# A change to a kernel

A Trainium2 kernel in raw Bass. Each change is traced through the code before it is run; then its result is given, and at the end why.

## The inputs

From the reference program:

~~~python
D_MODEL = 1024
BATCH = 1
SEQ = 512
DEPTH = 4
N_MIXERS = 3
N_FOX_LAYERS = (DEPTH + 2) // 3
N_GLA_LAYERS = (DEPTH + 1) // 3
N_GDN_LAYERS = DEPTH // 3
RMS_EPS = 1e-6
FOX_HEADS = 8
FOX_HEAD_DIM = D_MODEL // FOX_HEADS
FOX_WIDTH = FOX_HEADS * FOX_HEAD_DIM
FOX_BLOCK = 128
FOX_FGATE_BIAS = 3.0
FOX_IN_DIM = 4 * FOX_WIDTH + FOX_HEADS
GLA_HEADS = 4
GLA_KEY_DIM = D_MODEL // 2 // GLA_HEADS
GLA_VAL_DIM = D_MODEL // GLA_HEADS
GLA_WIDTH = GLA_HEADS * GLA_VAL_DIM
GLA_RANK = 16
GLA_TAU = 16.0
GLA_CHUNK = 64
GLA_IN_DIM = 2 * GLA_HEADS * GLA_KEY_DIM + 2 * GLA_WIDTH + GLA_RANK
GDN_QK_HEADS = 4
GDN_V_HEADS = 8
GDN_HEAD_DIM = D_MODEL // GDN_V_HEADS
GDN_WIDTH = GDN_V_HEADS * GDN_HEAD_DIM
GDN_CONV = 4
GDN_CHUNK = 64
GDN_CONV_DIM = 2 * GDN_QK_HEADS * GDN_HEAD_DIM + GDN_WIDTH
GDN_IN_DIM = GDN_CONV_DIM + GDN_WIDTH + 2 * GDN_V_HEADS
DEPTH_2 = 2
CHUNK = 64
Q_BLOCK = 128
N_MIXERS_2 = 2
ATTN_HEADS = 8
ATTN_HEAD_DIM = 64
ROPE_DIM = ATTN_HEAD_DIM // 4
def setup_inputs(seed=0):
    out = dict(first_inputs(seed))
    for name, value in second_inputs(seed + 1).items():
        if name != "x":
            out[name + "_2"] = value
    return out
def setup_inputs(seed=0):
    import zlib
    import numpy as np
    out = dict(_drawn_inputs(seed))
    spreads = {}
    factors = {'fox_q_gain': 8.0,
     'fox_k_gain': 8.0,
     'gla_o_gain': 3.705,
     'gdn_o_gain': 5.068,
     'attn_lambda_q1_2': 171.264,
     'attn_lambda_q2_2': 8.0,
     'attn_lambda_k2_2': 8.0,
     'attn_subln_g_2': 126.862,
     'attn_lambda_k1_2': 8.0}
    for name, (base, spread) in spreads.items():
        noise = np.random.default_rng([zlib.crc32(name.encode()), seed]).standard_normal(out[name].shape)
        drawn = base * np.exp(spread * noise) if base else spread * noise
        out[name] = jnp.asarray(drawn.astype(out[name].dtype))
    for name, factor in factors.items():
        out[name] = (out[name] * factor).astype(out[name].dtype)
    return out
~~~

## The kernel

This version passes the check below. Parts that the changes do not touch are left out, as marked.

~~~python
from contextlib import ExitStack
import concourse.bass as bass
import numpy as np
from concourse import mybir
F32 = mybir.dt.float32
F32R = mybir.dt.float32r
BF16 = mybir.dt.bfloat16
ALU = mybir.AluOpType
ACT = mybir.ActivationFunctionType
AX = mybir.AxisListType.X
P = 128
SEQ = 512
D = 1024
TT = SEQ // P
KT = D // P
COLS = 512
HALF = 4
D_FF = 2816
FT = D_FF // P
FOX_HEADS = 8
# ... lines 21 to 24 left out
ATTN_HEADS = 8
CHUNK = 64
RMS_EPS = 1e-6
LN_EPS = 1e-5
# ... lines 29 to 34 left out
DVE_STEPS = (1, 4, 7, 9, 11, 14, 17)
LAST_STEP = 17
BUILD_TURNS = 5
# ... lines 38 to 43 stand in the diff
    steps = []
    for c in range(2, 16):
        steps += [(c, 0), (c, 1)]
# ... lines 47 to 56 left out
def rotary_tables():
    half = 8
# ... lines 59 to 73 left out
def plan(layers):
    stages = []
    at = dict(pair=0, full=0, filled=0, act=0, dve=0, gated=0, small=0, loads=0, rms=0, roots=0,
              squares=0, norms=0, added=0, mixer={})
    def stage(kind, pairs=0, panels=0, full=0, filled=0, act=0, dve=0, gated=0,
              small=0, loads=0, rms=0, roots=0, squares=0, norms=0, added=0, **more):
        st = dict(kind=kind, panels=panels, n_full=full, n_act=act, n_dve=dve, **{k: at[k] for k in at if k != "mixer"})
        st.update(more)
        st["nth"] = at["mixer"].get(kind, 0)
        at["mixer"][kind] = st["nth"] + 1
        before = stages[-1] if stages else None
        st["free0"] = (st["act"], st["dve"])
        if before and before["kind"] in ("project", "ffn_up") and kind in ("project", "ffn_up", "join"):
            st["free0"] = (st["act"] - before["n_act"] // before["panels"], st["dve"] - before["n_dve"] // before["panels"])
        st["after_fill"] = [s["kind"] for s in stages if s["kind"] not in ("prep", "loads")][-1:] in (["fill"], ["join"])
        st["mixer"] = [s["kind"] for s in stages if s["kind"] not in ("prep", "loads")][-1:] in (
            [["fox"], ["gla"], ["gdn"], ["attn"]])
        earlier = [s["norm"] for s in stages if "norm" in s]
        st["source"] = "xn" if earlier[-1:] == ["rms"] else "x"
        stages.append(st)
        for key, n in (("pair", pairs), ("full", full), ("filled", filled), ("act", act), ("dve", dve),
                       ("gated", gated), ("small", small), ("loads", loads), ("rms", rms),
                       ("roots", roots), ("squares", squares), ("norms", norms), ("added", added)):
            at[key] += n
    def fill(norm, which=0):
        stage("fill", filled=8, dve=8, norm=norm, which=which, rms=int(norm == "rms"),
              roots=TT * (norm != "plain"), last=False)
    def join(weights, layer, keep, norm, which, last=False):
# ... lines 102 to 108 stand in the diff
        plain = layers[n + 1] == "attn"
        join(weights, layer, 1.0, "plain" if plain else "rms", n + 1)
    def loads(n):
        if n < len(layers) and layers[n] in PREP_LOADS:
            stage("loads", layer_kind=layers[n], layer=layers[:n].count(layers[n]), loads=PREP_LOADS[layers[n]])
    def project(weights, layer, col, panels, rows, by, to, gated=0, sides=()):
        stage("project", pairs=panels, panels=panels, full=3 * panels, weights=weights, layer=layer, col=col,
              rows=rows, by=by, to=to, sides=sides, nth_layer=0, act=4 * panels * (by == "act"), dve=4 * panels * (by == "dve"), gated=gated)
    n_fox = n_ffn = 0
    loads(0)
    for n, name in enumerate(layers):
# ... lines 120 to 134 left out
        if name == "gdn":
            stage("prep", layer_kind="gdn", layer=0, small=1)
            project("gdn_w_in", 0, 0, 4, False, "dve", "conv", sides=(None, "gdn logits", "gdn turned", "gdn sums"))
            stage("gdn", layer=0, pairs=2, full=6, gated=KT, squares=16, norms=2, roots=2)
            loads(n + 1)
            mixed(n, "gdn_w_out", 0)
        if name == "attn":
# ... lines 142 to 149 stand in the diff
            project("conv_w_in_2", 0, D, 2, False, "act", "copy A")
            project("conv_w_in_2", 0, 2 * D, 2, False, "dve", "gated conv")
            project("conv_w_in_2", 0, 0, 2, False, "dve", "gate G", gated=KT)
            join("conv_w_out_2", 0, ALPHA, "ln1", n_ffn)
# ... lines 154 to 160 left out
def six_mixer_stack(nc, t, out):
# ... lines 162 to 164 left out
    with ctx:
        base = -(-nc.sbuf_base // 64) * 64
        KB = 1024
        def sb(name, offset_kb, shape, dt=F32):
            return nc.alloc_sbuf_tensor_at(name, shape, dt, offset=base + int(offset_kb * KB))
        raw = sb("weights_raw", 0, [P, 2, HALF, COLS])
        w_hi = sb("weights_high", 16, [P, 2, HALF, COLS], F32R)
# ... lines 172 to 176 left out
        buf_b = sb("B", 112, [P, 8, SEQ])
        buf_c = sb("C", 128, [P, 8, SEQ])
        buf_d = sb("D", 144, [P, 8, SEQ])
        c_rows = buf_c[:].rearrange("p (t c) n -> p t (c n)", t=TT)
        g_hi = sb("gated_high", 160, [P, KT, SEQ], F32R)
        g_lo = sb("gated_low", 176, [P, KT, SEQ], F32R)
# ... lines 183 to 189 left out
        C0 = 200
        N_CONSTS = 8
        ident = sb("identity", C0, [P, P])
# ... lines 193 to 199 left out
        soft = sb("softmax_statistics", C0 + 2.875, [P, 32])
# ... lines 201 to 204 left out
        cols = sb("columns", C0 + 4.5, [P, 96])
        vec = sb("vectors", C0 + 4.875, [P, 64])
        logf = sb("log_forget", 118, [P, SEQ])
        logf_e = sb("log_forget_part", 120, [P, SEQ])
# ... lines 209 to 220 stand in the diff
        lam_rows = sb("lambda_vectors", C0 + 5.375, [P, 4, 64])
        lam_work = sb("lambda_work", C0 + 6.375, [P, 64])
        low_rank = sb("gate_low_rank", 160, [P, SEQ])
# ... lines 224 to 248 left out
        selector = sb("row_selector", 192, [P, 16, P])
        gated_conv = sb("gated_convolution", 198, [P, SEQ])
        q_t = sb("queries", 160, [P, FOX_HEADS, SEQ])
        k_t = sb("keys", 176, [P, FOX_HEADS, SEQ])
# ... lines 253 to 259 left out
        cum_split = sb("cumulated_high_and_low", 196, [P, SEQ], F32R)
        def norm_scratch(name, offset_kb):
# ... lines 262 to 268 stand in the diff
        bank = [ctx.enter_context(nc.psum_tensor(f"bank{n}", [P, SEQ], F32)) for n in range(8)]
        def sem(name):
# ... lines 271 to 278 left out
        dve_freed = sem("banks_freed_by_dve")
# ... lines 280 to 290 left out
        gated_raw = sem("gated_raw_done")
        gated_high = sem("gated_high_done")
        gated_low = sem("gated_low_done")
# ... lines 294 to 303 left out
        rows_r = sem("norm_rows_done")
        fox = {n: sem("fox_" + n) for n in (
            "consts", "logits", "log", "cum_rows", "cum_split", "squares", "sums", "rows", "rows_turned", "q_taken", "k_taken",
# ... lines 307 to 314 stand in the diff
            "inner_full", "inner", "out_full", "out_taken", "update", "state", "z_taken", "spread")}
        gdn = {n: sem("gdn_" + n) for n in (
            "silu", "rows", "turned", "logits", "logs", "g", "sums", "columns", "exps", "factors", "spread", "qk_ready", "keys_full",
            "keys_rows", "z_taken", "values_full", "values_rows", "selector", "norm_spread")}
# ... lines 319 to 331 left out
        def prep_loads(st):
            kind, layer = st["layer_kind"], st["layer"]
# ... lines 334 to 357 left out
        def gated_tile(st, h):
            if st["kind"] == "project":
                return gated_conv
            if st["kind"] == "fox":
                return fox_gated[:, h % 2]
            n = "gdn out" if st["kind"] == "gdn" else st["kind"]
            return scratch_at[n]["gated" if h % 2 == 0 else "gated_second"]
# ... lines 365 to 371 left out
        def wait_bank(eng, st, j, b):
            if b < 3:
                eng.wait_ge(bank_full, st["full"] + 3 * j + b + 1)
            else:
                eng.wait_ge(w_used[1], st["pair"] + j + 1)
        block = ctx.enter_context(nc.Block())
        @block.sync
        def _(sp):
            for tt in range(TT):
                sp.dma_start(x[:, tt], t["x"][0, tt * P:tt * P + P]).then_inc(x_loaded[tt], 16)
            def load_slot(pair, odd, parts):
                if not (isinstance(pair, int) and pair == 0):
                    sp.wait_ge(w_split, 8 * pair - 4 + 4 * odd)
                for dst, src in parts:
                    sp.dma_start(raw[:, odd][dst], src).then_inc(w_loaded[odd], 16)
            for st in stages:
                if st["kind"] == "project":
# ... lines 389 to 395 left out
                    panel(st["pair"], slice(st["col"], st["col"] + COLS))
                    if st["panels"] > 2:
                        with sp.Fori(1, st["panels"]) as j:
# ... lines 399 to 406 stand in the diff
                                ((slice(None), slice(2 * m, 2 * m + 2)),
                                 w[:, HALF * odd + 2 * m:HALF * odd + 2 * m + 2, col:col + COLS]) for m in range(2)])
                if st["kind"] == "ffn_up":
                    half = COLS // 2
# ... lines 411 to 434 left out
        def _(pool):
            pool.memset(ident[:], 0.0).then_inc(pool_step, 1)
# ... lines 437 to 467 left out
        def _(pe):
            pe.wait_ge(consts, N_CONSTS)
            def all_free(st):
                for s, n in ((act_freed, st["act"]), (dve_freed, st["dve"])):
                    if n:
                        pe.wait_ge(s, n)
# ... lines 474 to 619 left out
            def piece(pair, b, odd, dst, rows):
                for k in range(HALF):
                    if b == 0:
                        pe.wait_ge(w_split, 8 * pair + 4 * odd + k + 1)
                    kt = HALF * odd + k
                    if rows:
                        sides = [v[:, kt, b * P:b * P + P] for v in (xt_hi, xt_lo)], [v[:, odd, k] for v in (w_hi, w_lo)]
                    else:
                        sides = [v[:, odd, k, b * P:b * P + P] for v in (w_hi, w_lo)], [v[:, kt] for v in (xt_hi, xt_lo)]
                    ins = three(dst[:], *sides, kt == 0, kt == KT - 1)
                if b == 3:
                    ins.then_inc(w_used[odd], 1)
                elif odd:
                    ins.then_inc(bank_full, 1)
            def norm_sums(st, rows, n_rows, dst, base=0, norm=0):
                squares = scratch(st, norm)["squares"]
                for k, row in enumerate(rows):
                    pe.wait_ge(squares_done, st["squares"] + base + k + 1)
                    ins = pe.matmul(dst[0:n_rows], pick[:, 15 - row:15 - row + n_rows], squares[:, k % 2],
                                    start=k == 0, stop=k == len(rows) - 1)
                    ins.then_inc(squares_used, 1)
            def spread(st, n, counter, freed, n_rows, dst, norm=0):
                if n >= 4:
                    pe.wait_ge(gated_raw, st["gated"] + freed(n))
                pe.matmul(dst[:], selector[0:n_rows, n], scratch(st, norm)["reciprocals"][0:n_rows], start=True, stop=True).then_inc(counter, 1)
            for st in stages:
# ... lines 646 to 653 left out
                if kind == "join":
                    slots, n_slots = st["slots"], len(st["slots"])
                    hi, lo = (h_hi, h_lo) if st["up"] else (g_hi, g_lo)
                    def slot_is_split(n):
                        k0, k = slots[n]
                        if st["up"]:
                            pe.wait_ge(h_low, FT * st["layer"] + k0 + k)
                        else:
                            pe.wait_ge(gated_low, st["gated"] - KT + k0 + k)
                    def add_slot(n, b, opens=False):
# ... lines 664 to 667 left out
                        for j, m in order:
                            if opens:
                                pe.wait_ge(w_split, 8 * (st["pair"] + n // 2) + 4 * (n % 2) + 2 * m + j + 1)
                            first, last = n == 0 and m == 0, n == n_slots - 1 and m == k - 1
# ... lines 672 to 676 left out
                    for n in range(n_slots - 2):
                        slot_is_split(n)
                        order = (2, 3, 0, 1) if st["up"] and n == 0 else range(TT)
                        for m, b in enumerate(order):
                            if n == 0 and m == 0:
                                for s, v in zip((act_freed, dve_freed), st["free0"]):
                                    if v:
                                        pe.wait_ge(s, v)
# ... lines 685 to 690 stand in the diff
                                    pe.wait_ge(gated_raw, st["gated"])
                            ins = add_slot(n, b, m == 0)
                        ins.then_inc(w_used[n % 2], 1)
# ... lines 694 to 710 left out
                if kind == "fox":
                    def rows_pair(p, half):
                        at, tiles = 8 * (st["pair"] + p), (2 * half, 2 * half + 1)
                        for odd in range(2):
                            for b in tiles:
                                if not odd and p:
                                    pe.wait_ge(fox["rows"], 16 * nth + 4 * p + b - 3)
                                elif not odd:
                                    pe.wait_ge(dve_freed, st["dve"] - 6 + 2 * b)
                                    if b == 0 and st["act"]:
                                        pe.wait_ge(act_freed, st["act"])
                                for k in range(HALF):
                                    if b == 0:
                                        pe.wait_ge(w_split, at + 4 * odd + k + 1)
                                    kt = HALF * odd + k
# ... lines 726 to 754 left out
                    def scores(n):
# ... lines 756 to 758 left out
                        dst, keys = bank[2 + n % 3], (i + 1) * P
# ... lines 760 to 772 left out
                    def weigh(h):
# ... lines 774 to 780 left out
                        ins.then_inc(fox["out_full"], 1)
                    for p in range(4):
# ... lines 783 to 789 left out
                        if p == 0:
                            pe.wait_ge(dve_freed, st["dve"])
# ... lines 792 to 798 left out
                    n_all = FOX_HEADS * TT
# ... lines 800 to 804 left out
                    for n in range(n_all):
# ... lines 806 to 809 left out
                        turn(n)
                        if n % TT == 3 and n > TT:
# ... lines 812 to 825 stand in the diff
                                .then_inc(diff["scores"], 1)
# ... lines 827 to 861 stand in the diff
                            pe.wait_ge(gla["z_taken"], c - 1)
                        piece(st["pair"] + c // 4, c % 4, odd, bank[c % 2], False)
                    pe.wait_ge(dve_freed, st["dve"] - 4)
# ... lines 865 to 868 left out
                    pe.wait_ge(gla["keys"], GLA_HEADS)
# ... lines 870 to 885 left out
                    for tt in range(TT):
# ... lines 887 to 889 left out
                        if tt:
                            pe.wait_ge(gla["out_taken"], 2 * tt)
# ... lines 892 to 1096 left out
        def _(act):
            steps = [0]
            def link(ins):
                steps[0] += 1
                ins.then_inc(act_step, 1)
                act.wait_ge(act_step, steps[0])
# ... lines 1103 to 1112 left out
            def weights_high(pair, odd):
                if isinstance(pair, int) and pair >= n_pairs:
                    return
                used = [] if isinstance(pair, int) and pair == 0 else [(w_used[odd], pair)]
                wait_all(act, (w_loaded[odd], 32 * (pair + 1)), *used)
                act.activation(w_hi[:, odd], raw[:, odd], ACT.Copy).then_inc(w_high, 1)
            def high(st, h):
                if st["kind"] == "project":
                    act.wait_ge(dve_freed, st["dve"] + h + 1)
                else:
                    act.wait_ge(gated_raw, st["gated"] + h + 1)
                act.activation(g_hi[:, h], gated_tile(st, h)[:], ACT.Copy).then_inc(gated_high, 1)
            def root(st, n, ap):
                act.wait_ge(root_in, st["roots"] + n + 1)
                act.activation(ap, ap, ACT.Sqrt).then_inc(root_out, 1)
            def square_tiles(st, tiles, base=0, norm=0):
                squares = scratch(st, norm)["squares"]
                for k, src in enumerate(tiles):
                    n = st["squares"] + base + k
                    if k >= 2 or base == 2:
                        act.wait_ge(squares_used, n - 1)
                    o = squares[:, k % 2] if len(src.shape) == 2 else \
                        squares[:, k % 2].rearrange("p (t n) -> p t n", t=TT)
                    act.activation(o, src, ACT.Square).then_inc(squares_done, 1)
# ... lines 1137 to 1165 left out
            for st in stages:
# ... lines 1167 to 1252 left out
                if kind == "fox":
# ... lines 1254 to 1266 left out
                    def exponentials(n):
# ... lines 1268 to 1271 left out
                        keys = (i + 1) * P
# ... lines 1273 to 1298 left out
                    for p in range(4):
# ... lines 1300 to 1309 left out
                        if p == 0:
# ... lines 1311 to 1313 left out
                            act.activation(e, e, ACT.Ln, bias=1.0).then_inc(fox["log"], 1)
# ... lines 1315 to 1317 left out
                    n_all = FOX_HEADS * TT
# ... lines 1319 to 1333 left out
                    take_out(FOX_HEADS - 1)
                    for h in range(4, FOX_HEADS):
                        high(st, h)
# ... lines 1337 to 1342 stand in the diff
                        for c in range(2):
                            act.wait_ge(diff["max"], 2 * n + c + 1)
# ... lines 1345 to 1378 stand in the diff
                        act.activation(buf_d[:, n], bank[n % 2][:], ACT.Silu).then_inc(gla["z_taken"], 1)
                    take_gate(0)
                    take_gate(1)
                    for tt in range(TT):
                        act.wait_ge(gla["keys_turned"], tt + 1)
                        if tt == 0:
                            act.wait_ge(gla["keys"], GLA_HEADS)
                        act.activation(k_rows[:, tt], bank[4 + tt % 2][:], ACT.Copy).then_inc(gla["keys_rows"], 1)
                    for tt in range(TT):
                        for g in range(2):
                            act.wait_ge(gla["out_full"], 2 * tt + g + 1)
                            act.activation(buf_a[:, 4 * g:4 * g + 4, tt * P:tt * P + P],
                                           bank[4 + g][:].rearrange("p (n l) -> p n l", l=P), ACT.Copy)\
                                .then_inc(gla["out_taken"], 1)
# ... lines 1393 to 1398 left out
                    act.wait_ge(gla["out_taken"], 2 * TT)
# ... lines 1400 to 1411 left out
                if kind == "gdn":
# ... lines 1413 to 1441 left out
                    def take_step(tt, g, n):
# ... lines 1443 to 1446 left out
                        dst = {1: x2, 2: x3, 3: x4, 5: x1, 6: x2, 8: x3, 10: x4, 11: x1, 12: x3, 13: x4, 15: x1,
# ... lines 1448 to 1467 left out
        def _(dve):
            steps = [0]
            def link(ins):
                steps[0] += 1
                ins.then_inc(dve_step, 1)
                dve.wait_ge(dve_step, steps[0])
            def low(st, h):
                dve.wait_ge(gated_high, st["gated"] + h + 1)
                dve.tensor_tensor(g_lo[:, h], gated_tile(st, h)[:], g_hi[:, h].bitcast(F32), ALU.subtract).then_inc(gated_low, 1)
            def newton(u, y, t):
                link(dve.tensor_tensor(t, y, y, ALU.mult))
                link(dve.scalar_tensor_tensor(t, t, -0.5, u, ALU.mult, ALU.mult))
                return dve.scalar_tensor_tensor(y, t, 1.5, y, ALU.add, ALU.mult)
# ... lines 1481 to 1485 left out
            def norm_rows(st, src, n_rows, count, eps, norm=0, base=0, n_squares=16):
                dve.wait_ge(squares_used, st["squares"] + base + n_squares)
                u, y, t = [scratch(st, norm)[n][0:n_rows] for n in ("mean_squares", "reciprocals", "newton")]
                link(dve.tensor_scalar(u, src[0:n_rows], 1.0 / count, eps, ALU.mult, ALU.add))
                rsqrt(st, norm, u, t, y, t).then_inc(rows_r, 1)
            def make_selector(counter, n=16):
                dve.tensor_copy(selector[:, 0:n], ident[:, 0:n].unsqueeze(2).to_broadcast([P, n, P]))\
                    .then_inc(counter, 1)
# ... lines 1494 to 1520 left out
            def by_tile(ap):
                return ap.rearrange("p (t n) -> p t n", t=TT)
# ... lines 1523 to 1547 left out
                    dve.tensor_tensor_scan(x_, resets[:], a_, 0.0, ALU.mult, ALU.add).then_inc(gla["sums"], 1)
# ... lines 1549 to 1571 left out
            for st in stages:
                kind, nth = st["kind"], st["nth"]
                if kind in ("fill", "join"):
# ... lines 1575 to 1624 left out
                    def add(tt):
# ... lines 1626 to 1664 left out
                if kind == "project":
                    to = st["to"]
                    for j in range(st["panels"]):
                        if j < len(st.get("sides", ())) and st["sides"][j]:
                            side(st, st["sides"][j], j % 2)
                        for b in range(4 if st.get("by", "dve") == "dve" else 0):
# ... lines 1671 to 1673 left out
                            if to in ("A", "B", "C"):
                                dst = {"A": buf_a, "B": buf_b, "C": buf_c}[to]
                                o = c_rows[:, b, COLS * j:COLS * j + COLS] if st["rows"] else dst[:, n]
                                dve.tensor_copy(o, src[:]).then_inc(dve_freed, 1)
                            if to.startswith("rotary"):
                                scale = 64 ** -.5 if to[-1] == "A" else 1.0
                                dst = (buf_a if to[-1] == "A" else buf_b)[:, n]
                                dve.tensor_copy(rotary_in[:], src[:]).then_inc(dve_freed, 1)
                                dve.wait_ge(dve_freed, st["dve"] + n + 1)
                                link(dve.stream_shuffle(rotary_sin[:], rotary_in[:], SWAP))
# ... lines 1684 to 1690 stand in the diff
                                for k in range(3):
                                    s = 3 - k
                                    ins = dve.scalar_tensor_tensor(y[:, s:], src[:, :SEQ - s],
# ... lines 1694 to 1697 left out
                                ins.then_inc(dve_freed, 1)
                            if to == "gated conv":
# ... lines 1700 to 1702 left out
                                dve.tensor_tensor(buf_a[:, n], buf_a[:, n], src[:], ALU.mult).then_inc(dve_freed, 1)
                                dve.wait_ge(dve_freed, st["dve"] + n + 1)
                                taps(buf_b[:, n], buf_a[:, n], [cols[:, 8 * k + n:8 * k + n + 1] for k in range(3)])
                            if to == "gate G":
                                if n:
                                    low(st, n - 1)
                                    dve.wait_ge(gated_low, st["gated"] + n)
                                dve.tensor_tensor(gated_conv[:], buf_b[:, n], src[:], ALU.mult).then_inc(dve_freed, 1)
                    if to == "gate G":
                        low(st, KT - 1)
                if kind == "ffn_up":
                    def up(j, four, first=False):
                        for m in range(2):
                            if m == 0:
                                dve.wait_ge(bank_full, st["full"] + 3 * j + 3)
# ... lines 1718 to 1722 left out
                            dve.tensor_tensor(hidden[:, m], gate_act[:, m], bank[4 * four + 2 + m][:], ALU.mult)\
                                .then_inc(dve_freed, 1)
# ... lines 1725 to 1734 left out
                if kind == "fox":
# ... lines 1736 to 1791 left out
                        dve.tensor_scalar(p, p, s, None, ALU.mult).then_inc(fox["normed"], 1)
                    def take_values(c):
                        p, b = 4 + c // 4, c % 4
                        wait_bank(dve, st, p, b)
                        half = p // 6
                        dve.tensor_copy(c_rows[:, b, COLS * half:COLS * half + COLS], bank[c % 2][:])\
                            .then_inc(fox["v_taken"], 1)
                    def gate(h):
                        dve.wait_ge(fox["silu"], 2 * nth + 1 + h // 4)
                        dve.wait_ge(fox["out_taken"], 8 * nth + h + 1)
                        if h >= 2:
                            dve.wait_ge(gated_low, st["gated"] + h - 1)
                        dve.tensor_tensor(fox_gated[:, h % 2], buf_d[:, h], q_t[:, h], ALU.mult).then_inc(gated_raw, 1)
# ... lines 1805 to 1815 left out
                    n_all = FOX_HEADS * TT
# ... lines 1817 to 1828 left out
                    for h in range(4, FOX_HEADS):
                        gate(h)
                        if h > 4:
# ... lines 1832 to 1838 stand in the diff
                    link(dve.tensor_scalar(lam_work[:, 2:3], lam_work[:, 2:3], LAM_INIT, None, ALU.subtract))
                    neg_lam = lam_work[:, 2:3]
                    def pair_max(n):
                        for c in range(2):
                            k = 2 * (n % 2) + c
# ... lines 1844 to 1850 stand in the diff
                        k = 2 * (n % 2)
                        link(dve.reciprocal(soft[:, 8 + k:10 + k], soft[:, 4 + k:6 + k]))
                        link(dve.tensor_tensor(soft[:, 12 + k:13 + k], soft[:, 9 + k:10 + k], neg_lam, ALU.mult))
                        p0, p1 = [pair_probs[:, n % 2, c, 0:(n % TT + 1) * P] for c in range(2)]
# ... lines 1855 to 1876 stand in the diff
                        dve.wait_ge(gla["decays"], 2 * h + 2)
                        link(dve.scalar_tensor_tensor(buf_b[:, h], buf_a[:, h], float(P) ** -.5, decayed[:, h],
                                                      ALU.mult, ALU.mult))
# ... lines 1880 to 1882 left out
                        dve.tensor_tensor(o, k, d_[:, :, CHUNK - 1:CHUNK].to_broadcast([P, 8, CHUNK]), ALU.mult)\
                            .then_inc(gla["keys"], 1)
# ... lines 1885 to 1890 left out
                    for c in range(7):
                        if c % 2 == 0 and c // 2 + 1 < TT:
                            if c >= 2:
                                dve.wait_ge(gla["out_full"], c - 2)
# ... lines 1895 to 2073 left out
~~~

## The check

Each version is built for the chip and then run in the instruction-level simulator with its race detector on. The run must end, and the outputs must be finite and agree with the reference within bounds. A version can fail by a data race, a semaphore race, a deadlock, NaN or inf, wrong values, a read of memory that it has not written, or a refusal by the build. The simulator fills memory that was never written with NaN and refuses most reads of bytes that still belong to an earlier tile.

## Change 1, to the kernel above

~~~diff
--- before.py
+++ after.py
@@ -38,6 +38,7 @@
 TURNS = BUILD_TURNS + LAST_STEP
 RECURRENCE_TURNS = (1, 3, 6, 9)
 GLA_FILLERS = {0: (2, 0), 1: (2, 1), 2: (3, 0), 3: (3, 1), 5: (4, 0), 6: (4, 1)}
+VALUE_STEPS = {0: (4, 0), 1: (4, 1), 4: (5, 0), 5: (5, 1), 8: (6, 0), 9: (6, 1), 12: (7, 0), 13: (7, 1)}
 FOX_COLS = (0, COLS, D, D + COLS, 2 * D, 3 * D, 2 * D + COLS, 3 * D + COLS)
 FOX_ROWS = (True, True, True, True, True, False, True, False)
 def fox_fillers():
@@ -102,7 +103,7 @@
         kts = FT if weights.startswith("ffn") else KT
         sizes = [1, 1] + [2] * 10 if kts == FT else [2] * 4
         slots = [(sum(sizes[:n]), k) for n, k in enumerate(sizes)]
-        stage("join", fox=n_fox + 1 if weights.startswith("fox") else 0, pairs=len(slots) // 2, full=2 * TT - 1, filled=0 if last else 8, dve=0 if last else 8,
+        stage("join", fox=n_fox + 1 if weights.startswith("fox") else 0, attn=weights.startswith("attn"), pairs=len(slots) // 2, full=2 * TT - 1, filled=0 if last else 8, dve=0 if last else 8,
               weights=weights, layer=layer, keep=keep, norm=norm, which=which, rms=int(norm == "rms"),
               roots=TT * (norm != "plain"), added=2 * TT, slots=slots, last=last, up=weights.startswith("ffn"))
     def mixed(n, weights, layer):
@@ -142,8 +143,7 @@
             stage("prep", layer_kind="attn", layer=0)
             project("attn_w_qkv_2", 0, 0, 2, False, "dve", "rotary A")
             project("attn_w_qkv_2", 0, D, 2, False, "dve", "rotary B")
-            project("attn_w_qkv_2", 0, 2 * D, 2, True, "act", "copy C")
-            stage("attn", gated=KT, squares=8, norms=1, roots=1)
+            stage("attn", layer=0, pairs=2, full=6, gated=KT)
             join("attn_w_o_2", 0, ALPHA, "ln1", n_ffn)
         if name == "conv":
             stage("prep", layer_kind="conv", layer=0)
@@ -209,12 +209,10 @@
         every_one = sb("scan_ones", 122, [P, SEQ])
         cum_rows = sb("cumulated_rows", C0 + 5.375, [P, SEQ])
         pick = sb("column_pick", C0 + 7.375, [P, 31])
-        q_n = sb("q_normalised", 64, [P, 2, SEQ])
-        k_n = sb("k_normalised", 68, [P, 2, SEQ])
-        squares = sb("squares", 72, [P, 2, SEQ])
-        probs = sb("probs", 76, [P, 2, SEQ])
-        probs_t = sb("probs_transposed", 80, [P, 2, TT, SEQ])
-        pair_probs = sb("pair_probs", 64, [P, 2, 2, SEQ])
+        pair_probs = sb("pair_probs", 176, [P, 2, 2, SEQ])
+        pair_probs_t = sb("pair_probs_transposed", 192, [P, 2, SEQ])
+        pair_squares = sb("pair_squares", 196, [P, 2, SEQ])
+        pair_norms = sb("pair_norms", C0 + 6.875, [P, 4, 32])
         rotary = sb("rotary_tables", 192, [P, 2, SEQ])
         rotary_in = sb("rotary_source", 196, [P, SEQ])
         rotary_sin = sb("rotary_shuffled", 198, [P, SEQ])
@@ -262,7 +260,7 @@
             return {"squares": sb(name + "_squares", offset_kb, [P, 2, SEQ]),
                     **{n: sb(f"{name}_{n}", offset_kb + at, [P, SEQ]) for n, at in (
                         ("gated_second", 4), ("gated", 6), ("reciprocals", 8), ("mean_squares", 10), ("newton", 12))}}
-        scratch_at = {"attn": norm_scratch("attn", 64), "gla": norm_scratch("gla", 112),
+        scratch_at = {"gla": norm_scratch("gla", 112),
                       "gdn": norm_scratch("gdn", 160), "gdn out": norm_scratch("gdn_out", 64)}
         def scratch(st, norm=0):
             return scratch_at[st["kind"] + (" out" if norm else "")]
@@ -307,8 +305,8 @@
             "v_taken", "z_taken", "silu", "scores", "exps", "normed", "max", "turned", "turned_used", "out_full",
             "out_taken")}
         diff = {n: sem("attn_" + n) for n in (
-            "selector", "lam_in", "lam_out", "scores", "max", "exps", "mixed", "turned", "turned_used", "out_full",
-            "out_taken", "spread")}
+            "lam_in", "lam_out", "rotated", "v_taken", "scores", "max", "exps", "mixed", "turned", "turned_used", "weighed",
+            "out_taken", "squares", "sums", "logs", "roots", "normed", "rows", "rows_turned")}
         fox_rsqrt = sem("fox_head_norms_done")
         gla = {n: sem("gla_" + n) for n in (
             "low_rows", "gates", "abs", "log", "sums", "decays", "keys", "keys_turned", "keys_rows",
@@ -399,8 +397,9 @@
                             panel(st["pair"] + j, bass.ds(st["col"] + COLS * j, COLS))
                     else:
                         panel(st["pair"] + 1, slice(st["col"] + COLS, st["col"] + 2 * COLS))
-                if st["kind"] in ("fox", "gla", "gdn"):
-                    w = t[st["kind"] + "_w_in"][st["layer"]].rearrange("(kt p) n -> p kt n", p=P)
+                if st["kind"] in ("fox", "gla", "gdn", "attn"):
+                    w = t["attn_w_qkv_2" if st["kind"] == "attn" else st["kind"] + "_w_in"][st["layer"]]\
+                        .rearrange("(kt p) n -> p kt n", p=P)
                     for p, col in enumerate(FOX_COLS if st["kind"] == "fox" else (2 * D, 2 * D + COLS)):
                         for odd in range(2):
                             load_slot(st["pair"] + p, odd, [
@@ -685,6 +684,9 @@
                             if n == 0 and st["mixer"] and st["fox"]:
                                 done = (("z_taken", 8), ("exps", 32), ("turned_used", 32), ("out_taken", 8))[m]
                                 pe.wait_ge(fox[done[0]], done[1] * st["fox"])
+                            elif n == 0 and st["attn"]:
+                                done = ((diff["exps"], 64), (diff["exps"], 64), (diff["out_taken"], 8), (gated_low, st["gated"]))[b]
+                                pe.wait_ge(*done)
                             elif n == 0 and m == 2:
                                 all_free(st)
                                 if st["mixer"]:
@@ -812,14 +814,17 @@
                             weigh(n // TT - 1)
                     weigh(FOX_HEADS - 1)
                 if kind == "attn":
-                    all_free(st)
+                    def value_piece(c, odd):
+                        if not odd and c >= 4:
+                            pe.wait_ge(diff["v_taken"], max(4, c))
+                        piece(st["pair"] + c // 4, c % 4, odd, bank[min(c, 4)], True)
                     def pair_scores(n):
                         h, i = divmod(n, TT)
-                        if n >= 3:
-                            pe.wait_ge(diff["exps"], 2 * n - 4)
+                        if n >= 2:
+                            pe.wait_ge(diff["exps"], 2 * n - 2)
                         keys = (i + 1) * P
                         for c in range(2):
-                            dst, rows = bank[2 * (n % 3) + c], slice(CHUNK * c, CHUNK * c + CHUNK)
+                            dst, rows = bank[2 * (n % 2) + c], slice(CHUNK * c, CHUNK * c + CHUNK)
                             pe.matmul(dst[:, 0:keys], buf_a[rows, h, i * P:i * P + P], buf_b[rows, h, 0:keys],
                                       start=True, stop=False)
                             pe.matmul(dst[:, i * P:keys], ident_b[:], mask2_b[:], start=False, stop=True)\
@@ -827,35 +832,48 @@
                     def turn_pair(n):
                         i = n % TT
                         pe.wait_ge(diff["mixed"], n + 1)
-                        if n:
-                            pe.wait_ge(diff["turned_used"], n)
+                        if n >= 2:
+                            pe.wait_ge(diff["turned_used"], n - 1)
                         for k in range(i + 1):
-                            ins = pe.transpose(bank[6][:, k * P:k * P + P],
+                            ins = pe.transpose(bank[6 + n % 2][:, k * P:k * P + P],
                                                pair_probs[:, n % 2, 0, k * P:k * P + P], ident[:])
                         ins.then_inc(diff["turned"], 1)
-                    def weigh_values(h):
-                        pe.wait_ge(diff["turned_used"], TT * (h + 1))
-                        if h:
+                    def weigh_values(n):
+                        h, i = divmod(n, TT)
+                        pe.wait_ge(diff["turned_used"], n + 1)
+                        pe.wait_ge(diff["v_taken"], 4 if h < 4 else 8)
+                        if h and i == 0:
                             pe.wait_ge(diff["out_taken"], h)
-                        for k in range(TT):
-                            ins = pe.matmul(bank[7][:, k * P:], c_rows[:, k, h * P:h * P + P],
-                                            probs_t[:, h % 2, k, k * P:], start=k == 0, stop=k == TT - 1)
-                        ins.then_inc(diff["out_full"], 1)
+                        for k in range(i + 1):
+                            ins = pe.matmul(bank[5][:, i * P:i * P + P], pair_probs_t[:, n % 2, k * P:k * P + P],
+                                            c_rows[:, k, h * P:h * P + P], start=k == 0, stop=k == i)
+                        ins.then_inc(diff["weighed"], 1)
+                    pe.wait_ge(dve_freed, st["dve"] - 4)
+                    for c in range(4):
+                        for odd in range(2):
+                            value_piece(c, odd)
+                    all_free(st)
+                    pe.wait_ge(diff["rotated"], 16)
                     n_all = ATTN_HEADS * TT
-                    pair_scores(0)
-                    pair_scores(1)
+                    for n in range(2):
+                        pe.wait_ge(diff["v_taken"], 2 * n + 2)
+                        pair_scores(n)
                     for n in range(n_all):
+                        if n in VALUE_STEPS:
+                            value_piece(*VALUE_STEPS[n])
+                        turn_pair(n)
                         if n + 2 < n_all:
                             pair_scores(n + 2)
-                        turn_pair(n)
-                        if n % TT == 1 and n > TT:
-                            weigh_values(n // TT - 1)
-                    weigh_values(ATTN_HEADS - 1)
-                    norm_sums(st, list(range(8)), 8, bank[2])
-                    pe.wait_ge(diff["selector"], 1)
-                    pe.wait_ge(rows_r, st["norms"] + 1)
+                        if n:
+                            weigh_values(n - 1)
+                    weigh_values(n_all - 1)
                     for h in range(ATTN_HEADS):
-                        spread(st, h, diff["spread"], lambda n: n - 3, 8, bank[4 + h % 4])
+                        pe.wait_ge(diff["normed"], h + 1)
+                        if h >= 2:
+                            pe.wait_ge(gated_low, st["gated"] + h - 1)
+                        for k in range(TT):
+                            ins = pe.transpose(bank[6 + h % 2][:, k * P:k * P + P], buf_d[:, h, k * P:k * P + P], ident[:])
+                        ins.then_inc(diff["rows_turned"], 1)
                 if kind == "gla":
                     def gate_piece(c, odd):
                         if not odd and c >= 2:
@@ -1337,6 +1355,11 @@
                 if kind == "attn":
                     act.wait_ge(diff["lam_in"], 1)
                     act.activation(lam_work[:, 0:2], lam_work[:, 0:2], ACT.Exp).then_inc(diff["lam_out"], 1)
+                    def take_value(c):
+                        wait_bank(act, st, c // 4, c % 4)
+                        half = c // 4
+                        act.activation(c_rows[:, c % 4, COLS * half:COLS * half + COLS], bank[min(c, 4)][:], ACT.Copy)\
+                            .then_inc(diff["v_taken"], 1)
                     def pair_exponentials(n):
                         i = n % TT
                         keys = (i + 1) * P
@@ -1345,34 +1368,56 @@
                             if n >= 2:
                                 act.wait_ge(diff["turned"], n - 1)
                             k = 2 * (n % 2) + c
-                            act.activation(pair_probs[:, n % 2, c, 0:keys], bank[2 * (n % 3) + c][:, 0:keys], ACT.Exp,
+                            act.activation(pair_probs[:, n % 2, c, 0:keys], bank[2 * (n % 2) + c][:, 0:keys], ACT.Exp,
                                            bias=soft[:, k:k + 1], accum_out=soft[:, 4 + k:5 + k])\
                                 .then_inc(diff["exps"], 1)
                     def take_pair(n):
-                        h, i = divmod(n, TT)
+                        keys = (n % TT + 1) * P
                         act.wait_ge(diff["turned"], n + 1)
-                        if h >= 2 and i == 0:
-                            act.wait_ge(diff["out_full"], h - 1)
-                        act.activation(probs_t[:, h % 2, 0:i + 1, i * P:i * P + P],
-                                       bank[6][:, 0:(i + 1) * P].rearrange("p (k n) -> p k n", n=P), ACT.Copy)\
+                        if n >= 2:
+                            act.wait_ge(diff["weighed"], n - 1)
+                        act.activation(pair_probs_t[:, n % 2, 0:keys], bank[6 + n % 2][:, 0:keys], ACT.Copy)\
                             .then_inc(diff["turned_used"], 1)
                     def take_out(h):
-                        act.wait_ge(diff["out_full"], h + 1)
-                        act.activation(buf_d[:, h], bank[7][:], ACT.Copy).then_inc(diff["out_taken"], 1)
+                        act.wait_ge(diff["weighed"], TT * h + TT)
+                        act.activation(buf_d[:, h], bank[5][:], ACT.Copy).then_inc(diff["out_taken"], 1)
+                        act.wait_ge(diff["out_taken"], h + 1)
+                        if h >= 2:
+                            act.wait_ge(diff["sums"], h - 1)
+                        act.activation(pair_squares[:, h % 2], buf_d[:, h], ACT.Square).then_inc(diff["squares"], 1)
+                    def roots(batch):
+                        u, y = [pair_norms[:, m, (0, 24)[batch]:(24, 32)[batch]] for m in (0, 1)]
+                        act.wait_ge(diff["logs"], batch + 1)
+                        link(act.activation(y, u, ACT.Ln))
+                        act.activation(y, y, ACT.Exp, scale=-0.5).then_inc(diff["roots"], 1)
+                    take_value(0)
+                    take_value(1)
+                    take_value(2)
+                    weights_high(st["pair"] + 1, 0)
+                    take_value(3)
+                    weights_high(st["pair"] + 1, 1)
                     n_all = ATTN_HEADS * TT
                     for n in range(n_all):
                         pair_exponentials(n)
                         if n:
                             take_pair(n - 1)
+                        if n - 1 in VALUE_STEPS:
+                            c, odd = VALUE_STEPS[n - 1]
+                            if odd:
+                                take_value(c)
+                            if c == 7:
+                                weights_high(st["pair"] + 2, odd)
                         if n % TT == 2 and n > TT:
                             take_out(n // TT - 1)
+                        if n == 30:
+                            roots(0)
                     take_pair(n_all - 1)
                     take_out(ATTN_HEADS - 1)
-                    act.wait_ge(diff["out_taken"], ATTN_HEADS)
-                    square_tiles(st, [buf_d[:, h] for h in range(ATTN_HEADS)])
-                    root(st, 0, scratch(st)["newton"][0:8])
+                    roots(1)
                     for h in range(ATTN_HEADS):
-                        high(st, h)
+                        act.wait_ge(diff["rows_turned"], h + 1)
+                        act.activation(g_hi[:, h], bank[6 + h % 2][:], ACT.Identity, scale=cols[:, 1:2])\
+                            .then_inc(gated_high, 1)
                 if kind == "gla":
                     def take_gate(n):
                         wait_bank(act, st, n // 4, n % 4)
@@ -1684,7 +1729,8 @@
                                 link(dve.scalar_tensor_tensor(dst, rotary_in[:], scale, rotary[:, 0], ALU.mult, ALU.mult))
                                 link(dve.scalar_tensor_tensor(rotary_sin[:], rotary_sin[:], scale, rotary[:, 1],
                                                               ALU.mult, ALU.mult))
-                                link(dve.tensor_tensor(dst, dst, rotary_sin[:], ALU.add))
+                                dve.tensor_tensor(dst, dst, rotary_sin[:], ALU.add).then_inc(diff["rotated"], 1)
+                                dve.wait_ge(diff["rotated"], n + (9 if to[-1] == "B" else 1))
                             if to == "conv":
                                 y = buf_a[:, n] if n < 8 else buf_b[:, n - 8]
                                 link(dve.tensor_scalar(y, src[:], cols[:, 48 + n:49 + n], None, ALU.mult))
@@ -1832,7 +1878,6 @@
                             low(st, h - 1)
                     low(st, FOX_HEADS - 1)
                 if kind == "attn":
-                    make_selector(diff["selector"])
                     dve.wait_ge(diff["lam_out"], 1)
                     link(dve.scalar_tensor_tensor(lam_work[:, 2:3], lam_work[:, 0:1], -1.0, lam_work[:, 1:2],
                                                   ALU.mult, ALU.add))
@@ -1844,7 +1889,7 @@
                             dve.wait_ge(diff["scores"], 2 * n + c + 1)
                             if n >= 2:
                                 dve.wait_ge(diff["exps"], 2 * (n - 2) + c + 1)
-                            dve.tensor_reduce(soft[:, k:k + 1], bank[2 * (n % 3) + c][:, 0:(n % TT + 1) * P], AX,
+                            dve.tensor_reduce(soft[:, k:k + 1], bank[2 * (n % 2) + c][:, 0:(n % TT + 1) * P], AX,
                                               ALU.max, negate=True).then_inc(diff["max"], 1)
                     def mix(n):
                         dve.wait_ge(diff["exps"], 2 * n + 2)
@@ -1855,22 +1900,48 @@
                         link(dve.tensor_scalar(p1, p1, soft[:, 12 + k:13 + k], None, ALU.mult))
                         dve.scalar_tensor_tensor(p0, p0, soft[:, 8 + k:9 + k], p1, ALU.mult, ALU.add)\
                             .then_inc(diff["mixed"], 1)
+                    def sum_heads(h):
+                        dve.wait_ge(diff["squares"], h + 1)
+                        dve.reduce_sum(pair_norms[:, 0, TT * h:TT * h + TT], by_tile(pair_squares[:, h % 2]), AX)\
+                            .then_inc(diff["sums"], 1)
+                    def mean_squares(batch):
+                        u = pair_norms[:, 0, (0, 24)[batch]:(24, 32)[batch]]
+                        dve.wait_ge(diff["sums"], (6, 8)[batch])
+                        dve.tensor_scalar(u, u, 1.0 / P, LN_EPS, ALU.mult, ALU.add).then_inc(diff["logs"], 1)
+                    def norm_factors(batch):
+                        u, y, w = [pair_norms[:, m, (0, 24)[batch]:(24, 32)[batch]] for m in range(3)]
+                        dve.wait_ge(diff["roots"], batch + 1)
+                        link(newton(u, y, w))
+                    def normalise(h):
+                        o = by_tile(buf_d[:, h])
+                        if h < 6:
+                            dve.wait_ge(diff["squares"], h + 1)
+                        y = pair_norms[:, 1, TT * h:TT * h + TT].unsqueeze(2).to_broadcast([P, TT, P])
+                        dve.tensor_tensor(o, o, y, ALU.mult).then_inc(diff["normed"], 1)
                     n_all = ATTN_HEADS * TT
                     pair_max(0)
                     for n in range(n_all):
                         if n + 1 < n_all:
                             pair_max(n + 1)
                         mix(n)
-                    norm_rows(st, bank[2], 8, P, LN_EPS, n_squares=8)
+                        if n % TT == 0 and n >= 2 * TT:
+                            sum_heads(n // TT - 2)
+                        if n == 29:
+                            mean_squares(0)
+                        if n == 31:
+                            norm_factors(0)
+                    normalise(0)
+                    normalise(1)
+                    sum_heads(6)
+                    sum_heads(7)
+                    mean_squares(1)
+                    norm_factors(1)
                     for h in range(ATTN_HEADS):
-                        dve.wait_ge(diff["spread"], h + 1)
-                        if h >= 2:
-                            dve.wait_ge(gated_low, st["gated"] + h - 1)
-                        dve.scalar_tensor_tensor(gated_tile(st, h)[:], buf_d[:, h], cols[:, 1:2], bank[4 + h % 4][:],
-                                                 ALU.mult, ALU.mult).then_inc(gated_raw, 1)
-                        if h:
-                            low(st, h - 1)
-                    low(st, ATTN_HEADS - 1)
+                        if h + 2 < ATTN_HEADS:
+                            normalise(h + 2)
+                        dve.wait_ge(gated_high, st["gated"] + h + 1)
+                        dve.scalar_tensor_tensor(g_lo[:, h], bank[6 + h % 2][:], cols[:, 1:2], g_hi[:, h].bitcast(F32),
+                                                 ALU.mult, ALU.subtract).then_inc(gated_low, 1)
                 if kind == "gla":
                     dve.wait_ge(w_used[1], st["pair"])
                     for h in range(GLA_HEADS):
~~~

### Trace

**Step 1, hunks.**
- `VALUE_STEPS` interleaves value tiles c=4..7 into the attn loop.
- `join` gains an `attn` flag.
- The plan drops the V project. `stage("attn", pairs=2, full=6, gated=KT)` drops the squares, norms and roots counts.
- SBUF: `pair_probs` moves to 176, `pair_probs_t` to 192, `pair_squares` to 196, `pair_norms` to C0+6.875. q_n, k_n, squares, probs and probs_t are removed.
- `scratch_at["attn"]` is removed and the `diff` semaphores are renamed.
- SP loads V weights in attn.
- PE join has attn waits. PE attn has value pieces, two score bank pairs, turns in banks 6/7, weighing in bank 5 and final transposes.
- ACT takes V, raises weights, squares, runs Ln/Exp roots and writes g_hi. DVE rotary increments `rotated`. DVE attn sums, normalises and writes g_lo.

**Step 2, counters in the plan.** `full=6, pairs=2` must match `piece`. Per panel, b=0..2 increment `bank_full` on odd (3) and b=3 increments both `w_used`. Two panels give 6 and 2, as the plan says. ACT copies now increment `v_taken`, and `act_freed` is neither counted nor incremented. Squares, norms and roots fall to 0 together with their producers. `gated_raw` is no longer incremented while `gated` still advances by 8. Does a later wait need it? The printed join wait sits under `st["mixer"]`. For attn's join the new `elif` comes earlier for every m. An ffn join follows ffn_up and the conv join follows project, so `mixer` is false. Conv's `high` waits on `dve_freed`. No printed wait starves if attn comes after fox/gla/gdn, as the input order (first model, then second) suggests. The layer list itself is not shown.

**Step 3, SP and weights.** `load_slot(pair+p, odd)` waits `w_split >= 8*pair-4+4*odd`, which is the split of the previous pair's same slot. The columns 2D and 2D+512 equal the old project's. Each slot increments `w_loaded` by 32 and `weights_high` waits 32*(pair+1). By the project pattern, ACT must raise pair+1 and pair+2 here. It raises (pair+1,0) after take_value(2), needing `w_used[0] >= pair+1` from piece(3,0), which PE issues without waiting on ACT's later work. It raises (pair+2,0) at n=13 and (pair+2,1) at n=14, after PE pieces (7,0) at n=12 and (7,1) at n=13. All four are present. The low split is in unseen lines.

**Step 4, first value tiles.** PE waits `dve_freed >= dve-4`, so B's panel 0 is taken. If the panels alternate banks 0-3 and 4-7 (that line is left out, though `free0` subtracts one panel), banks 0-3 are free. `all_free` then frees 4-7. ACT takes c=0..3 from banks 0..3, c=3 by `w_used[1] >= pair+1`. pair_scores(0) waits v_taken 2 (banks 0,1) and pair_scores(1) waits 4 (banks 2,3). `rotated >= 16` comes from 8+8 tiles, and DVE waits n+1 then n+9, which agrees.

**Step 5, late value tiles.** Piece (4,0) at n=0 and (4,1) at n=1 accumulate in bank 4. Piece (5,0) at PE n=4 waits v_taken 5. ACT does take_value(4) at its n=2, after exponentials(2), whose scores PE issued at n=0. Piece (7,0) at n=12 waits 7, from take_value(6) at ACT n=10. take_value(7) is at ACT n=14, and weighing head 4 (PE n=17) waits 8. The piece reads xt_hi/xt_lo. Their addresses are not printed, but all attn scratch has left 64..96.

**Step 6, score loop.** At n=0 PE does turn(0) after mixed 1, then scores(2) after exps 2, so banks 0,1 have been read by ACT, which itself waited on DVE's max. pair_max(1) needs scores(1), issued before the loop. At n=5: turn(5) waits mixed 6 and turned_used 4; scores(7) waits exps 12; weigh(4) waits turned_used 5 and out_taken 1. ACT take_out(0) is at n=6, after exponentials(6) (scores from PE n=4), take_pair(5) (turned 6, already issued; weighed 4 from PE n=4) and weighed 4. Nothing there waits on weigh(4), so there is no cycle. At n=31, turn(31) then weigh(30), weigh(31); ACT finishes take_pair(31).

**Step 7, reuse inside the loop.** exponentials(n) overwrites pair_probs of n-2 after turned n-1. take_pair(n) overwrites pair_probs_t after weighed n-1. turn(n) reuses its bank after turned_used n-1. Bank 5: each `start` clears bits for the whole bank, but per the Trainium skill's PSUM page it clears bits and not data. Each tile's group finishes before the next opens, so completed columns stand. ACT reads bank 5 only at weighed 4h+4, and PE rewrites it after out_taken h.

**Step 8, layout.** lhsT is [keys, queries] and rhs is values [keys, 128], so the result is [query, feature] for tile i. buf_d[:,h] holds four tiles, and `by_tile` reduction over features gives 4 sums per head at 4h..4h+4. Transposing returns [feature, query], so per-partition gain `cols[:,1:2]` fits. The causal span k ≤ i is kept.

**Step 9, norm chain.** sum_heads(0..5) fall at DVE n=8,12,..,28. take_out(h) at ACT n=4h+6 waits sums h-1. take_out(6) at 30 needs 5 (DVE n=24), and take_out(7) needs 6 (n=28). sum_heads(5) needs squares 6 from ACT n=26. mean_squares(0) at DVE n=29 feeds roots(0) at ACT n=30, and norm_factors(0) at DVE n=31 follows. mix(31) needs exps 64, issued after roots(0), which needs only DVE n=29. Batch 0 is columns 0..24, six heads; batch 1 is 24..32. y=exp(-0.5 ln u), then one Newton step with correct signs. Is same-engine visibility covered? mean_squares waits `sums`, norm_factors ends in `link`, ACT links Ln, and Square waits out_taken.

**Step 10, tail.** normalise(h<6) waits squares h+1. Heads 6,7 were covered by sum_heads. Could transposes into banks 6/7 meet take_pair reads? weigh(31) already waited turned_used 32. For h>=2 PE waits gated_low h-1, DVE's read of the same bank, itself after ACT's by gated_high. DVE normalises h+2 before blocking on gated_high h+1, so PE is never starved. ACT and DVE read PSUM and write SBUF, and a [P,1] scale pointer is legal.

**Step 11, aliasing.** pair_probs 176..184 lies under g_lo[0..3]; g_lo(0) follows gated_high, hence rows_turned, hence every turn. pair_probs_t and pair_squares (192..200) lie over the rotary buffers, whose last DVE use precedes rotated 16, which PE awaits before any scores. pair_norms is 512 bytes, 206.875..207.375, ending where `pick` begins and clear of lam_work (ends 206.625). It lies inside the cum_rows range. `scratch(st)` is no longer called for attn. Whether unseen fox lines name `probs` or `squares` cannot be seen. Fox fillers would read xt at those addresses, so it is unlikely.

**Step 12, join.** Order b=0..3 with waits exps 64, exps 64, out_taken 8, gated_low full. These fit bank pairs 0/1, 2/3, 4/5, 6/7. Bank 4's last read (v_taken 8) precedes the weighing of heads 4 to 7. DVE's eight g_lo writes need no join work, so the b=3 wait completes.

**Step 13, weighing.** No fault was found. The riskiest access is the final transposes into banks 6/7 shared by ACT and DVE, closed by `pe.wait_ge(gated_low, st["gated"] + h - 1)`. Residual doubt lies in unseen lines: removed names, the join's banks and any hidden `gated_raw` wait. The forecast is a pass.

Verdict before the run: it passes the check (chance of passing: 84 in 100).

### Result

The version passed the check. It also gave the right result on a Trainium2 chip.

## Why change 1 passed

A near version failed with a data race:

~~~text
PsumBankConflict: PSUM bank conflict (core 0): PE WRITE(bank6) and the earlier Activation READ(bank6) both use PSUM bank 6, partitions 0-31, and nothing orders them: the earlier instruction is Activation instruction #814 and engine PE is only synchronized with Activation instructions through #813.
Prior Instruction I-14125 : ACT Activation wait:S[attn_rows_turned]>=7 out=[dt.float32r@gated_high_59_set+3072:[[4096, 128], [1, 512]]] in=[dt.float32@bank6_set:[[512, 128], [1, 512]], 0, dt.float32@columns_81_set+1:[[96, 128], [1, 1]], 0] func=ActivationFunctionType.Identity  update:S[gated_high_done]++1
[cut]
~~~

From that version to this one:

~~~diff
--- before.py
+++ after.py
@@ -686,6 +686,6 @@
                                 pe.wait_ge(fox[done[0]], done[1] * st["fox"])
                             elif n == 0 and st["attn"]:
-                                done = (("exps", 64), ("exps", 64), ("out_taken", 8), ("rows_turned", 8))[b]
-                                pe.wait_ge(diff[done[0]], done[1])
+                                done = ((diff["exps"], 64), (diff["exps"], 64), (diff["out_taken"], 8), (gated_low, st["gated"]))[b]
+                                pe.wait_ge(*done)
                             elif n == 0 and m == 2:
                                 all_free(st)
~~~

The easiest place to break is the hand-over of banks 6 and 7 from the attn tail to the next `join`. In the tail PE transposes into `bank[6 + h % 2]`. ACT then reads that bank to write `g_hi`, and DVE reads it to write `g_lo`. The join's fourth tile, b=3, waits for `(gated_low, st["gated"])`, where `st["gated"]` already counts attn's eight heads. DVE's last increment follows its own read of bank 7, and each `g_lo` waits `gated_high` for its head. So that one wait covers both engines' reads, through h=7.

The near version waited `rows_turned` 8 instead, which PE itself increments and which says nothing about the readers. In its run PE writes bank 6 while the ACT read that waited `attn_rows_turned` >=7 (h=6) is unordered. PE was synchronized only through Activation #813. That fits h=5, since the last in-loop wait, at h=7, is `gated_low` at `st["gated"] + 6`.

The message gives the order rule. The Trainium skill's PSUM page adds that two engines on one bank and quadrant at once raise `PSUM_COLLISION`. The join's bank choice is in left-out lines, and the message shows that it reaches bank 6.

The trace in hindsight. The forecast was right. Step 12 decided it: it pairs the b=3 tile with "gated_low full" and banks 6/7, and step 10 supplies the link that DVE's read follows ACT's through `gated_high`. Step 13 ranked the in-tail reuse as riskiest, while the near version broke at the join. Step 12's bank pairs rested on left-out lines, and so did step 4's alternation of project banks; step 2 guessed the layer order and step 11 guessed about the fox lines. The pass settles, for this run, the doubts about removed names, a hidden `gated_raw` wait and the join's banks; the chip result was separately right.

To carry over. When a stage's last PSUM readers change, check that the next stage's first write to each of those banks waits on a counter that covers the last reader's read, and not only on one raised by the engine that filled the bank.
